# Two-layer latent and context backbone with four sequence mixers and gated FFN

A Trainium2 kernel in Tile, and a series of changes to it. Each change is traced through the code, then its result is given.

Each of the two layers computes modulation vectors in `ada`, normalises `x` in `norm_mod`, runs four mixers, merges them through gates into `acc`, and applies `out_proj` and `ffn` with residual additions into `x`. Most projections split each fp32 operand into `hi` and `lo` parts and accumulate three products in a PSUM bank, which VectorE or ScalarE then evacuates. `ada` is a generator that computes two 128-column blocks per step pair and writes two columns of the tile `mods[l]`; its steps are interleaved with the branch merges and the FFN loop. Tiles share tagged slot rings in SBUF and PSUM, while S5 data is re-laid out through DRAM tiles. Tile derives the waits between conflicting reads and writes from the order in which the code traces them.

## The inputs

The reference program's inputs, by name, type and shape:

~~~text
x: float32 [1, 512, 1024]
c: float32 [1, 1024]
ctx: float32 [1, 256, 1024]
c_ctx: float32 [1024]
w_ada: float32 [2, 1024, 6144]
b_ada: float32 [2, 6144]
norm1_g: float32 [2, 1024]
norm2_g: float32 [2, 1024]
w_in: float32 [2, 1024, 6432]
ssm_lam_re: float32 [2, 2, 16, 64]
ssm_lam_im: float32 [2, 2, 16, 64]
ssm_log_step: float32 [2, 2, 16]
ssm_b_re: float32 [2, 2, 16, 64, 16]
ssm_b_im: float32 [2, 2, 16, 64, 16]
ssm_c_re: float32 [2, 2, 16, 16, 64]
ssm_c_im: float32 [2, 2, 16, 16, 64]
ssm_d: float32 [2, 256]
ssm_w_glu: float32 [2, 256, 256]
lru_conv_w: float32 [2, 4, 256]
lru_conv_b: float32 [2, 256]
lru_wr: float32 [2, 2, 8, 32, 32]
lru_br: float32 [2, 2, 256]
lru_wi: float32 [2, 2, 8, 32, 32]
lru_bi: float32 [2, 2, 256]
lru_lam: float32 [2, 2, 256]
da_q_norm: float32 [2, 32]
da_k_norm: float32 [2, 32]
da_lam: float32 [2, 4, 32]
da_out_norm: float32 [2, 64]
gla_wa2: float32 [2, 2, 16, 128]
gla_ba: float32 [2, 2, 128]
gla_out_norm: float32 [2, 64]
w_branch: float32 [2, 4, 256, 1024]
w_out: float32 [2, 1024, 1024]
w_up: float32 [2, 1024, 5632]
ffn_conv_w: float32 [2, 3, 2816]
ffn_conv_b: float32 [2, 2816]
w_down: float32 [2, 2816, 1024]
~~~

## The kernel

This version passes the check below. Parts that the changes do not touch are left out, as marked.

~~~python
import math
from contextlib import ExitStack, nullcontext
import concourse.bass as bass
import concourse.tile as tile
from concourse import mybir
from concourse._compat import with_exitstack
F32 = mybir.dt.float32
F32R = mybir.dt.float32r
I32 = mybir.dt.int32
AF = mybir.ActivationFunctionType
ALU = mybir.AluOpType
AX = mybir.AxisListType
PSUM = bass.MemoryType.PSUM
DRAM = bass.MemoryType.DRAM
P = 128
D = 1024
KT = 8
NLAT = 512
NCTX = 256
T = NLAT + NCTX
DEPTH = 2
DFF = 2816
FT = DFF // P
EPS = 1e-6
LRU_C = 8.0
DA_HEAD = 32
GLA_DK = 32
NCH = T // 8
LN2_HI = 0.693145751953125
LN2_LO = 1.42860676533018e-06
TWO_PI = (6.28125, 0.0019350051879882812, 3.019916e-07)
MAGIC = 12582912.0
MIXER_FIRST = 1000000
PREP_LAST = 2000
DA_AHEAD = 2
EARLY = 6
VEC = (('b_ada', 48), ('norm1', 8), ('norm2', 8), ('ffn_w', 66), ('ffn_b', 22),
       ('lru_cw', 8), ('lru_cb', 2), ('lru_br', 4), ('lru_bi', 4), ('lru_lam', 4),
       ('q_g', 1), ('k_g', 1), ('da_out', 1), ('gla_ba', 2), ('gla_out', 1), ('da_lam', 4),
       ('lam_re', 16), ('lam_im', 16), ('log_step', 16))
VOFF = {}
NV = 0
for _n, _s in VEC:
    VOFF[_n] = (NV, _s)
    NV += _s
ORDER = ('x', 'cT', 'w_ada', 'w_in', 'w_v', 'w_ga', 'w_branch', 'w_out', 'w_up', 'w_down', 'vec',
         's5_b', 's5_c', 's5_d', 'w_glu', 'lru_w', 'gla_wa2', 'consts', 'masks', 'rope', 'cmask')
CONST = (('ident', 128), ('ones', 1), ('bo32', 128), ('bo64', 128), ('eye16', 16), ('sel', 2), ('hm', 4))
COFF = {}
NC = 0
for _n, _s in CONST:
    COFF[_n] = (NC, _s)
    NC += _s
def f32(ap):
    return ap.bitcast(F32)
@with_exitstack
def backbone(ctx, tc, xT, cT, w_ada, w_in, w_v, w_ga, w_branch, w_out, w_up, w_down, vec,
             s5_b, s5_c, s5_d, w_glu, lru_w, gla_wa2, consts, masks, rope, cmask, out, dbg=None):
    nc = tc.nc
    dbg = dbg or {}
    cpool = ctx.enter_context(tc.tile_pool(name="const", bufs=1))
    hp = ctx.enter_context(tc.tile_pool(name="hp", bufs=1))
    wp = ctx.enter_context(tc.tile_pool(name="wp", bufs=3))
    gp_ = ctx.enter_context(tc.tile_pool(name="gp", bufs=25))
    sp = ctx.enter_context(tc.tile_pool(name="sp", bufs=3))
    dp = ctx.enter_context(tc.tile_pool(name="dp", bufs=1, space=DRAM))
    psum = ctx.enter_context(tc.tile_pool(name="psum", bufs=1, space=PSUM))
    def X(name):
        return gp_.tile([P, T], F32, tag="xa", name=name, bufs=8)
    def Y(name, dt=F32):
        return gp_.tile([P, T], dt, tag="y", name=name, bufs=4)
    def Z(name, shape=None, dt=F32):
        return gp_.tile(shape or [P, T], dt, tag="z", name=name, bufs=8)
    def G(name, shape=None, dt=F32):
        return gp_.tile(shape or [P, T], dt, tag="m", name=name, bufs=8)
    def H(name, shape=None, dt=F32):
        return gp_.tile(shape or [P, 512], dt, tag="h", name=name, bufs=6)
    def Q(name, shape=None, dt=F32):
        return gp_.tile(shape or [P, 256], dt, tag="q", name=name, bufs=5)
    def S(name, n, dt=F32, bufs=2):
        return sp.tile([P, n], dt, tag=name, name=name, bufs=bufs)
    def PF(name):
        return psum.tile([P, 512], F32, tag="f", name=name, bufs=3)
    def PS(name):
        return psum.tile([P, 512], F32, tag="s", name=name, bufs=2)
    def P3(name):
        return psum.tile([P, 3, 512], F32, tag="w", name=name, bufs=1)
    def dump(name, ap):
        if name in dbg:
            n = ap.shape[1] if name[1:2] in "hx" or name[0] in "h" else ap.shape[1]
            if "1_" in name and name[0] != "h":
                n = NLAT
            nc.sync.dma_start(dbg[name][:, :n], ap[:, :n])
    c_raw = cpool.tile([P, KT, 2], F32, name="c_raw")
    nc.sync.dma_start(c_raw, cT)
    vt = [cpool.tile([P, NV], F32, name=f"vec{l}") for l in range(DEPTH)]
    for l in range(DEPTH):
        nc.sync.dma_start(vt[l], vec[l])
    cst = cpool.tile([P, NC], F32, name="cst")
    nc.sync.dma_start(cst, consts)
    def C(n):
        o, s = COFF[n]
        return cst[:, o:o + s]
    msk = cpool.tile([P, 2, P], I32, name="msk")
    ident = C('ident')
    epsc = cpool.tile([P, 1], F32, name="epsc")
    nc.vector.memset(epsc, EPS)
    tiny = cpool.tile([P, 1], F32, name="tiny")
    nc.vector.memset(tiny, 1e-30)
    def V(l, name):
        o, n = VOFF[name]
        return vt[l][:, o:o + n]
    cs = cpool.tile([P, KT, 32], F32, name="cs")
    nc.vector.memset(cs, 0.0)
    csig = cpool.tile([P, KT, 2], F32, name="csig")
# ... lines 116 to 118 left out
    for l in range(DEPTH):
        t = cpool.tile([P, 3, 4], F32, name=f"lru_s{l}")
# ... lines 121 to 133 left out
    LAT = (0, NLAT)
    CTX = (NLAT, T)
    last = [None]
    def load_raw(src, nk=KT, cols=P, tag="wraw"):
        t = wp.tile([P, nk, cols], F32, tag=tag, name="wraw", bufs=3)
        last[0] = nc.sync.dma_start(t, src).ins
        return t
    def after():
        return tc.issue_after(last[0])
    def load_split(src, nk=KT, cols=P):
        raw = load_raw(src, nk, cols)
        hi = wp.tile([P, nk, cols], F32R, tag="whi", name="whi", bufs=3)
        lo = wp.tile([P, nk, cols], F32R, tag="wlo", name="wlo", bufs=3)
        nc.scalar.copy(hi, raw)
        nc.vector.tensor_sub(lo, raw, f32(hi))
        return hi, lo
    def split(u, hi, lo, lo_t, hi_t, scale=None, eng=None):
        if scale is None:
            nc.scalar.copy(hi[:, lo_t:hi_t], u[:, lo_t:hi_t])
            nc.vector.tensor_sub(lo[:, lo_t:hi_t], u[:, lo_t:hi_t], f32(hi[:, lo_t:hi_t]))
        else:
            nc.scalar.activation(hi[:, lo_t:hi_t], u[:, lo_t:hi_t], AF.Copy, scale=scale)
            nc.vector.scalar_tensor_tensor(lo[:, lo_t:hi_t], u[:, lo_t:hi_t], scale, f32(hi[:, lo_t:hi_t]),
                                           op0=ALU.mult, op1=ALU.subtract)
    def proj(name, w, act, sg, use, c0=0, cut=None):
        whi, wlo = w
        n = len(act)
        for (a, b) in sg:
            ps = PF(name)
            step = cut or b - a
            for c in range(a, b, step):
                d = c + step
                for k in range(n):
                    hi, lo = act[k]
                    for (wt, x_, st, sp_) in ((whi, hi, k == 0, False), (whi, lo, False, False),
                                              (wlo, hi, False, k == n - 1)):
                        nc.tensor.matmul(ps[:, c - a:d - a], wt[:, k, c0:c0 + P], x_[:, c:d], start=st, stop=sp_)
            use(ps[:, 0:b - a], a, b)
    def proj_all(name, loads, act, parts, use, tail=2):
        n = len(loads)
        ws = {}
        for m in range(n - tail):
            w = load_split(*loads[m])
            proj(name, w, act, parts, lambda ps, a, b: use(m, ps, a, b))
        ws = [load_split(*loads[m]) for m in range(n - tail, n)]
        for pt in parts:
            for i, m in enumerate(range(n - tail, n)):
                proj(name, ws[i], act, [pt], lambda ps, a, b: use(m, ps, a, b))
    def proj_tok(l, which, h, name):
        vt_ = [Z(f"{name}{i}", [P, 3, 256]) for i in range(2)]
        w2 = [load_split(w_v[l, which][:, 4 * i:4 * i + 4, :], nk=4, cols=256) for i in range(2)]
        for tt in range(T // P):
            ps = PF("ps_v" + name)
            for k in range(KT):
                hi, lo = h[k]
                whi, wlo = w2[k // 4]
                for (a, wt, st, sp_) in ((hi, whi, k == 0, False), (lo, whi, False, False), (hi, wlo, False, k == KT - 1)):
                    nc.tensor.matmul(ps[:, 0:256], a[:, tt * P:(tt + 1) * P], wt[:, k % 4, :], start=st, stop=sp_)
            nc.scalar.copy(vt_[tt // 3][:, tt % 3, :], ps[:, 0:256])
        return vt_
    def mmf(name, terms, sg, use):
        for (a, b) in sg:
            ps = PS(name)
            for i, (lhsT, rhs) in enumerate(terms):
                nc.tensor.matmul(ps[:, 0:b - a], lhsT, rhs[:, a:b], start=i == 0, stop=i == len(terms) - 1)
            use(ps[:, 0:b - a], a, b)
    mods = [cpool.tile([P, 48, 2], F32, name=f"mod{l}") for l in range(DEPTH)]
    def ada(l, pairs, first=False):
        mod = mods[l]
        def close(pr, ps, sb, prev):
            if ps is None:
                ps = PF("ps_ac")
            for j in range(2):
                with tc.issue_after(prev) if prev is not None else nullcontext():
                    nc.tensor.matmul(ps[:, 2 * P + 2 * j:2 * P + 2 * j + 2], sb[:, j * P:(j + 1) * P], C('sel'),
                                     start=True, stop=True)
            b0 = pr // KT * 2 * KT + pr % KT
            b = slice(b0, b0 + KT + 1, KT)
            nc.vector.tensor_tensor(mod[:, b, :], ps[:, 2 * P:2 * P + 4].rearrange("p (a b) -> p a b", b=2),
                                    V(l, 'b_ada')[:, b].unsqueeze(2).broadcast_to([P, 2, 2]), op=ALU.add)
        pend = None
        for i, pr in enumerate(pairs):
            ps = PF("ps_ada")
            for j in range(2):
                raw = load_raw(w_ada[l, pr, j], nk=4, cols=2 * P, tag=("wraw", "whi", "wlo")[(2 * i + j) % 3] if first else "wraw")
                for g in range(4):
                    mi = nc.tensor.matmul(ps[32 * g:32 * g + 32, 0:2 * P], cs[:, 4 * j + g, :], raw[:, g, :],
                                          start=j == 0, stop=j == 1, tile_position=(0, 32 * g))
                if j == 0 and first:
                    yield mi.ins
            if first:
                sb = gp_.tile([P, 2 * P], F32, tag="gate", name="adas", bufs=2)
            else:
                sb = S("adas", 2 * P)
            nc.scalar.copy(sb, ps[:, 0:2 * P])
            if first:
                if pend is not None:
                    close(*pend, mi.ins)
                pend = (pr, ps, sb)
                yield mi.ins
            else:
                yield
                close(pr, ps, sb, None)
                yield
        if pend is not None:
            close(*pend, None)
    FIRST = range(KT)
    REST = range(KT, 3 * KT)
    def norm_mod(l, x, g, sh, sc, parts, marks=(None, None)):
        mod = mods[l]
        A = S("modA", 16)
        A3 = A.rearrange("p (k i) -> p k i", i=2)
        for k in range(KT):
            nc.vector.tensor_scalar(A3[:, k, :], mod[:, sc * KT + k, :], 1.0, g[:, k:k + 1], ALU.add, ALU.mult)
        res = []
        for k in range(KT):
            hi = hp.tile([P, T], F32R, tag=f"hh{k}", name="hi")
            lo = hp.tile([P, T], F32R, tag=f"hl{k}", name="lo")
            res.append((hi, lo))
        pn = P3("ps_n")
        acc = None
        for k in range(KT):
            sq = G("sq")
            for (a, b) in parts:
                nc.scalar.activation(sq[:, a:b], x[k][:, a:b], AF.Square)
                if acc is not None:
                    nc.vector.tensor_add(sq[:, a:b], acc[:, a:b], sq[:, a:b])
            acc = sq
            if k == KT - 1:
                warm = S("n_warm", 1)
                nc.scalar.activation(warm, sq[:, 0:1], AF.Sqrt)
        ms, rs, nw = S("n_ms", 6), S("n_rs", 6), S("n_nw", 6)
        pr = {}
        for i, (a, b) in enumerate(parts):
            t0, t1 = a // P, b // P
            pt = pn[:, 0, :] if i == 0 else PS("ps_n")
            for t in range(t0, t1):
                with tc.issue_after(marks[0]) if marks[0] is not None else nullcontext():
                    nc.tensor.matmul(pt[:, t:t + 1], acc[:, t * P:(t + 1) * P], C('ones'), start=True, stop=True)
            mv, rv, nv = ms[:, t0:t1], rs[:, t0:t1], nw[:, t0:t1]
            nc.vector.tensor_scalar(mv, pt[:, t0:t1], 1.0 / D, EPS, ALU.mult, ALU.add)
            nc.scalar.activation(rv, mv, AF.Sqrt)
            nc.vector.reciprocal(rv, rv)
            nc.vector.tensor_mul(nv, rv, rv)
            nc.vector.tensor_mul(nv, nv, mv)
            nc.vector.tensor_scalar(nv, nv, -0.5, 1.5, ALU.mult, ALU.add)
            nc.vector.tensor_mul(rv, rv, nv)
            pb = PS("ps_n") if i else None
            for t in range(t0, t1):
                pr[t] = (pb if i else pn[:, 1 + t // 4, :], (t - t0) % 4 * P)
                with tc.issue_after(marks[1]) if marks[1] is not None else nullcontext():
                    nc.tensor.matmul(pr[t][0][:, pr[t][1]:pr[t][1] + P], rs[:, t:t + 1].broadcast_to([P, P]), ident,
                                     start=True, stop=True)
        for (a, b) in parts:
            cuts = [(max(a, c), min(b, d), i) for i, (c, d) in enumerate((LAT, CTX)) if max(a, c) < min(b, d)]
            for k in range(KT):
                hi, lo = res[k]
                full = G("full")
                for (c, d, i) in cuts:
                    pb, o = pr[c // P]
                    nc.vector.tensor_mul(full[:, c:d], x[k][:, c:d], pb[:, o:o + d - c])
                    nc.scalar.activation(full[:, c:d], full[:, c:d], AF.Identity, scale=A3[:, k, i:i + 1],
                                         bias=mod[:, sh * KT + k, i:i + 1])
                nc.scalar.copy(hi[:, a:b], full[:, a:b])
                nc.vector.tensor_sub(lo[:, a:b], full[:, a:b], f32(hi[:, a:b]))
        return res
# ... lines 300 to 304 left out
        def use(ps, a, b):
            nc.scalar.activation(r[:, a:b], ps, AF.Ln, bias=epsc, scale=1.0 / n)
# ... lines 307 to 309 left out
    def exp_acc(dst, src, n):
# ... lines 311 to 323 left out
        nc.vector.scalar_tensor_tensor(dst, p, 1.0, ki.bitcast(F32), op0=ALU.add, op1=ALU.mult)
    def cmul(o_re, o_im, a_re, a_im, b_re, b_im, t1, t2, neg_im=False):
        tt = nc.vector.tensor_tensor
        tt(t1, a_re, b_re, op=ALU.mult)
# ... lines 328 to 333 left out
    for l in range(DEPTH):
        s5w.append(dict(
            win=dp.tile([2, 2, P, 8 * P], F32, name=f"s5win{l}"),
            wout=dp.tile([2, 2, P, 8 * P], F32, name=f"s5wout{l}"),
            k=dp.tile([2, P, 240], F32, name=f"s5k{l}"),
            ph=dp.tile([2, 2, P, 8 * NCH], F32, name=f"s5ph{l}"),
            r8=cpool.tile([P, 16], F32, name=f"s5r8{l}")))
    def first():
        return tc.high_priority(offset=MIXER_FIRST)
    def s5_prep(l):
        W = s5w[l]
# ... lines 345 to 367 left out
        pw = sp.tile([P, 2, 9, 16], F32, tag="p_pw", name="p_pw", bufs=1)
# ... lines 369 to 383 left out
        px = sp.tile([P, 2, 2, 16], F32, tag="p_px", name="p_px", bufs=1)
# ... lines 385 to 406 left out
        for d in range(2):
# ... lines 408 to 413 left out
            L = 1
# ... lines 415 to 431 left out
        for hf in range(2):
            kps = []
            for d in range(2):
# ... lines 435 to 454 left out
                ks = slice(None) if d == 0 else slice(None, None, -1)
                def pwb(ri, n, rev):
                    t = pw[:, ri, 0:n, o:o + 4]
                    t = t.rearrange("p k g -> p g k")
                    if rev:
                        t = t[:, :, ::-1]
                    return t
# ... lines 462 to 525 left out
    def s5_u(l, h, sg_all):
        ud = dp.tile([2, 8, 16, 8, NCH], F32, name=f"s5u{l}")
        for i in range(2):
            w = load_split(w_in[l, 0 * 2 + i])
            us = Z("us", [P, 8, NCH])
            def use(ps, a, b):
                nc.scalar.copy(us[:, :, a // 8:b // 8], ps.rearrange("p (j s) -> p s j", s=8))
            proj("ps_u", w, h, sg_all, use)
            nc.sync.dma_start(ud[i].rearrange("g c s j -> (g c) (s j)"), us.rearrange("p s j -> p (s j)"))
        return ud
    def s5_mix(l, ud, lat_only):
        W = s5w[l]
        e = NLAT if lat_only else T
        nj = e // 8
        U = [Z(f"U{i}", [P, 8, NCH]) for i in range(2)]
        for i in range(2):
            nc.sync.dma_start(U[i], ud[i].rearrange("g c s j -> (c s) g j"))
        yd = dp.tile([2, 8, 16, 2, 4, NCH], F32, name=f"s5y{l}")
# ... lines 544 to 549 left out
        def pair(name):
            t = G(name, [P, 2, 4, NCH])
            return t, t[:, 0], t[:, 1]
        def states(hf, d):
            phs, cph, sph = pair("phs")
            for ri in range(2):
                nc.sync.dma_start(fl(phs[:, ri]), W['ph'][d, ri][:, hf * 384:hf * 384 + 384])
            vs = []
            for ri in range(2):
                wt = H("win")
                nc.sync.dma_start(wt, W['win'][d, ri, :, hf * 512:hf * 512 + 512].rearrange("(k c) q -> c k q", k=8))
                ps = PS("ps_v")
                for g in range(4):
                    for g2 in range(2):
                        gi = (hf * 4 + g) * 2 + g2
                        nc.tensor.matmul(ps[64 * g2:64 * g2 + 64, g * NCH:(g + 1) * NCH],
                                         wt[:, g * P + 64 * g2:g * P + 64 * g2 + 64],
                                         U[gi // 8][:, gi % 8, :], start=True, stop=True)
                vs.append(ps[:, 0:4 * NCH].rearrange("p (g n) -> p g n", n=NCH))
            yield
            _, x_r, x_i = pair("X")
            _, t1, dec = pair("s5t")
            for (dst, a, b, op) in ((x_r, 0, 1, ALU.add), (x_i, 1, 0, ALU.subtract)):
                for (m, j) in pieces[d]:
                    v.tensor_tensor(dst[:, :, m], cph[:, :, m], vs[a][:, :, j], op=ALU.mult)
                    v.tensor_tensor(t1[:, :, m], sph[:, :, m], vs[b][:, :, j], op=ALU.mult)
                v.memset(t1[:, :, 0:1], 0.0)
                v.memset(dst[:, :, 0:1], 0.0)
                v.tensor_tensor(dst, dst, t1, op=op)
            o = d * 8 + hf * 4
            v.tensor_copy(dec, W['r8'][:, o:o + 4].unsqueeze(2).broadcast_to([P, 4, NCH]))
            v.memset(dec[:, :, 0:1], 0.0)
            yield
            v.tensor_tensor_scan(fl(x_r), fl(dec), fl(x_r), 0.0, ALU.mult, ALU.add)
            v.tensor_tensor_scan(fl(x_i), fl(dec), fl(x_i), 0.0, ALU.mult, ALU.add)
            _, hr, hi = pair("Hs")
            for (dst, a, b, op) in ((hr, x_r, x_i, ALU.subtract), (hi, x_i, x_r, ALU.add)):
                v.tensor_tensor(t1, cph, a, op=ALU.mult)
                v.tensor_tensor(dec, sph, b, op=ALU.mult)
                for (j, m) in outs[d]:
                    v.tensor_tensor(dst[:, :, j], t1[:, :, m], dec[:, :, m], op=op)
            yield
            return hr, hi
        def readout(hf, hs):
            wo = []
            for d in range(2):
                for ri in range(2):
                    wt = H("wout")
                    nc.sync.dma_start(wt, W['wout'][d, ri, :, hf * 512:hf * 512 + 512])
                    wo.append(wt)
            toep = []
            for g in range(4):
                tt_ = Q("toep", [P, 2, P])
                for g2 in range(2):
                    kv = W['k'][hf, g * 32 + g2 * 16:g * 32 + g2 * 16 + 16, 7 * 16:7 * 16 + P]
                    kv = bass.AP(kv.tensor, kv.offset, [kv.ap[0], (-16, 8), kv.ap[1]])
                    nc.sync.dma_start(tt_[:, g2, :], kv)
                toep.append(tt_)
            py = [PS("ps_y") for _ in range(2)]
            prev = [None, None]
            for g in range(4):
                for g2 in range(2):
                    gi = (hf * 4 + g) * 2 + g2
                    q = slice(64 * g2, 64 * g2 + 64)
                    pv = py[g2][:, g * NCH:(g + 1) * NCH]
                    with (tc.issue_after(prev[g2]) if prev[g2] is not None else nullcontext()):
                        for d in (1, 0):
                            for ri in range(2):
                                nc.tensor.matmul(pv, wo[d * 2 + ri][q, g * P:(g + 1) * P], hs[d][ri][q, g, :],
                                                 start=d == 1 and ri == 0, stop=False)
                        mi = nc.tensor.matmul(pv, toep[g][:, g2, :], U[gi // 8][:, gi % 8, :], start=False, stop=True)
                    prev[g2] = mi.ins
            ysb = G("ysb", [P, 2, 4, NCH])
            for g2 in range(2):
                nc.scalar.copy(ysb[:, g2, :, :nj], py[g2][:, 0:4 * NCH].rearrange("p (g n) -> p g n", n=NCH)[:, :, :nj])
            nc.sync.dma_start(yd[hf].rearrange("t c a g j -> (t c) (a g) j")[:, :, :nj],
                              ysb.rearrange("p a g j -> p (a g) j")[:, :, :nj])
            yield
        h0 = [None, None]
        h1 = [None, None]
        for d in range(2):
            h0[d] = yield from states(0, d)
        h1[0] = yield from states(1, 0)
        yield from readout(0, h0)
        h1[1] = yield from states(1, 1)
        yield from readout(1, h1)
        zs = []
        for i in range(2):
            yf = G("yf", [P, 8, NCH])
            nc.sync.dma_start(yf[:, :, :nj], yd[i].rearrange("t c a g j -> (c a g) t j")[:, :, :nj])
            z = G("s5z")
            nc.scalar.activation(z[:, :e].rearrange("p (j t) -> p t j", t=8), yf[:, :, :nj], AF.Gelu_apprx_tanh)
            zs.append(z)
        wg = H("wglu", [P, 2, 256])
        nc.sync.dma_start(wg, w_glu[l])
        sg = [LAT] if lat_only else [LAT, CTX]
        res = []
        for m in range(2):
            t = G("s5t")
            def use(ps, a, b):
                nc.scalar.activation(t[:, a:b], ps, AF.Tanh, scale=0.5)
            mmf("ps_glu", [(wg[:, k, m * P:(m + 1) * P], zs[k]) for k in range(2)], sg, use)
            v.scalar_tensor_tensor(t[:, :e], t[:, :e], 1.0, zs[m][:, :e], op0=ALU.add, op1=ALU.mult)
            hi, lo = Y("yhi", dt=F32R), Y("ylo", dt=F32R)
            split(t, hi, lo, 0, e, scale=0.5)
            res.append((hi, lo))
            yield
        return res
    def lru_in(l, h, sg_all, sg):
        v = nc.vector
        e = sg[-1][1]
        cw, cb = V(l, 'lru_cw'), V(l, 'lru_cb')
        xcs, gys = [], []
        for i in range(2):
            w = load_split(w_in[l, 2 + i])
            xc = Z("xc")
            def use(ps, a, b):
                nc.scalar.activation(xc[:, a:b], ps, AF.Identity, scale=cw[:, i * 4 + 2:i * 4 + 3], bias=cb[:, i:i + 1])
                for k, off in ((0, -2), (1, -1), (3, 1)):
                    lo_, hi_ = max(a, a - off), min(b, b - off)
                    v.scalar_tensor_tensor(xc[:, lo_:hi_], ps[:, lo_ + off - a:hi_ + off - a],
                                           cw[:, i * 4 + k:i * 4 + k + 1], xc[:, lo_:hi_], op0=ALU.mult, op1=ALU.add)
            proj("ps_lx", w, h, sg_all, use)
            xcs.append(xc)
        for i in range(2):
            w = load_split(w_in[l, 4 + i])
            gy = Z("gy")
            proj("ps_ly", w, h, sg, lambda ps, a, b: nc.scalar.activation(gy[:, a:b], ps, AF.Gelu_apprx_tanh))
            gys.append(gy)
        return xcs, gys
    def lru_mix(l, xcs, gys, lat_only):
        v = nc.vector
        e = NLAT if lat_only else T
        hsc, hbr, hbi = lru_s[l]
        res = []
        for i in range(2):
            hsum = None
            for d in range(2):
                c = d * 2 + i
                wt = sp.tile([P, 2, P], F32, tag="lruw", name="lruw", bufs=2)
                nc.sync.dma_start(wt, lru_w[l, d, i])
                tr, ti, a, th = G("tr"), G("ti"), G("la"), G("lth")
                dst = (tr, ti)
                bb_ = (hbr, hbi)
                for j in range(2):
                    pw_ = PS("ps_ri")
                    nc.tensor.matmul(pw_, wt[:, j, :], xcs[i][:, 0:NLAT], start=True, stop=True)
                    nc.scalar.activation(dst[j][:, 0:NLAT], pw_, AF.Tanh, scale=0.5, bias=bb_[j][:, c:c + 1])
                pw_ = PS("ps_ri")
                for j in range(2):
                    nc.tensor.matmul(pw_[:, j * NCTX:(j + 1) * NCTX], wt[:, j, :], xcs[i][:, NLAT:T], start=True, stop=True)
                for j in range(2):
                    nc.scalar.activation(dst[j][:, NLAT:T], pw_[:, j * NCTX:(j + 1) * NCTX], AF.Tanh, scale=0.5,
                                         bias=bb_[j][:, c:c + 1])
                nc.scalar.activation(th, tr, AF.Tanh, scale=hsc[:, c:c + 1], bias=hsc[:, c:c + 1])
                nc.scalar.activation(a, tr, AF.Exp, scale=hsc[:, c:c + 1], bias=hsc[:, c:c + 1])
                nc.scalar.activation(tr, a, AF.Square)
                v.scalar_tensor_tensor(th, tr, 1.0, th, op0=ALU.add, op1=ALU.mult)
                nc.scalar.activation(th, th, AF.Sqrt, scale=-0.25, bias=tiny)
                v.scalar_tensor_tensor(ti, ti, 1.0, xcs[i], op0=ALU.add, op1=ALU.mult)
                v.tensor_mul(ti, ti, th)
                hh = G("lh")
                if d == 0:
                    v.tensor_tensor_scan(hh[:, NLAT:T], a[:, NLAT:T], ti[:, NLAT:T], 0.0, ALU.mult, ALU.add)
                    v.tensor_tensor_scan(hh[:, 0:NLAT], a[:, 0:NLAT], ti[:, 0:NLAT], hh[:, T - 1:T], ALU.mult, ALU.add)
                    hsum = hh
                else:
                    v.tensor_tensor_scan(hh[:, ::-1], a[:, ::-1], ti[:, ::-1], 0.0, ALU.mult, ALU.add)
                    v.tensor_add(hsum[:, :e], hsum[:, :e], hh[:, :e])
                yield
            v.tensor_mul(hsum[:, :e], hsum[:, :e], gys[i][:, :e])
            hi, lo = Y("yhi", dt=F32R), Y("ylo", dt=F32R)
            split(hsum, hi, lo, 0, e)
            res.append((hi, lo))
            yield
        return res
    def da_qk(l, h, i, sg_all, sg):
        qk = []
        for which, base, s_ in (("q", 6, sg), ("k", 8, sg_all)):
# ... lines 729 to 733 left out
    def da_prep(l, i, qk, sg, qgs, rp):
        v = nc.vector
        stk = []
        for which, z, s_, gain in (("q", qk[0], sg, qgs), ("k", qk[1], [LAT, CTX], V(l, 'k_g'))):
# ... lines 738 to 748 left out
            dd = dp.tile([4, 2, 32, T], F32, name=f"dstk{l}{i}{which}")
# ... lines 750 to 753 left out
    def da_stack(stk, hh, sg):
# ... lines 755 to 769 left out
        return res
    def da_mix(l, qks, vt_, lat_only):
        v = nc.vector
        e = NLAT if lat_only else T
# ... lines 774 to 863 left out
    def da_out(l, o, og, e, sg):
        r = group_rstd(o, C('bo64'), 64, sg, "do")
        nc.vector.scalar_tensor_tensor(o[:, :e], o[:, :e], og, r[:, :e], op0=ALU.mult, op1=ALU.mult)
        hi, lo = Y("yhi", dt=F32R), Y("ylo", dt=F32R)
        split(o, hi, lo, 0, e)
        return hi, lo
    def gla_in(l, h, sg_all, sg):
        e = sg[-1][1]
        ga = Z("ga")
        w = load_raw(w_ga[l], cols=32)
        for (a, b) in sg_all:
            ps = PF("ps_ga")
            for k in range(KT):
                hi, lo = h[k]
                g = k % 4
                q = slice(32 * g, 32 * g + 32)
                for x_, st, sp_ in ((hi, k < 4, False), (lo, False, k >= 4)):
                    nc.tensor.matmul(ps[q, 0:b - a], w[:, k, :], f32(x_)[:, a:b], start=st, stop=sp_, tile_position=(0, 32 * g))
            nc.scalar.copy(ga[:, a:b], ps[:, 0:b - a])
        w = load_split(w_in[l, 12])
        q = Z("gq")
        proj("ps_gq", w, h, sg, lambda ps, a, b: nc.scalar.activation(q[:, a:b], ps, AF.Copy, scale=GLA_DK ** -0.5))
        w = load_split(w_in[l, 13])
        k = Z("gk")
        proj("ps_gk", w, h, sg_all, lambda ps, a, b: nc.scalar.copy(k[:, a:b], ps))
        vt_ = proj_tok(l, 1, h, "gv")
        sgs = []
        for i in range(2):
            w = load_split(w_in[l, 16 + i])
            t = Z("gsg")
            def use(ps, a, b):
                nc.scalar.activation(t[:, a:b], ps, AF.Tanh, scale=0.5)
                nc.vector.scalar_tensor_tensor(t[:, a:b], t[:, a:b], 1.0, ps, op0=ALU.add, op1=ALU.mult)
            proj("ps_gg", w, h, sg, use)
            sgs.append(t)
        return ga, q, k, vt_, sgs
    def gla_mix(l, ga, q, k, vt_, sgs, lat_only):
# ... lines 901 to 912 left out
            def use(ps, a, b):
                nc.scalar.activation(t[:, a:b], ps, AF.Abs, bias=ba[:, d:d + 1])
                v.tensor_scalar(m[:, a:b], ps, ba[:, d:d + 1], 0.0, ALU.add, ALU.min)
# ... lines 916 to 965 left out
        def scores(tt):
            As = []
            for d in range(2):
# ... lines 969 to 975 left out
                A = H("gA")
# ... lines 977 to 1027 left out
        return res
    def drain(gen):
        while True:
            try:
                next(gen)
            except StopIteration as s:
                return s.value
    def chain(*gens):
        for g in gens:
            yield from g
    def zipgen(main, fill, n):
        for _ in main:
            for _ in range(n):
                next(fill, None)
            yield
    def weave(main, fill, n=1, flush=True):
        val = None
        while True:
# ... lines 1046 to 1056 left out
    def gate(l, b, m, h, sg, t):
        w = load_split(w_in[l, 18 + b * 8 + m])
        proj("ps_g", w, h, sg, lambda ps, a, b: nc.scalar.activation(t[:, a:b], ps, AF.Tanh, scale=0.5))
        return t
    def merge_branch(l, b, h, y, acc, sg, first, gates=()):
        v = nc.vector
        wb = None
        for m in range(KT):
# ... lines 1065 to 1068 left out
            else:
                t = gate(l, b, m, h, sg, gp_.tile([P, T], F32, tag="gate", name="gate", bufs=2))
            if first:
                acc.append(X("acc"))
            def use(ps, a, b):
                dst = acc[m] if first else t
                v.scalar_tensor_tensor(dst[:, a:b], t[:, a:b], 1.0, ps, op0=ALU.add, op1=ALU.mult)
                if not first:
                    v.tensor_add(acc[m][:, a:b], acc[m][:, a:b], t[:, a:b])
            proj("ps_p", wb, y, sg, use, c0=(m % 4) * P)
            yield
    def out_proj(l, acc, x, sg, parts):
        e = sg[-1][1]
        hs = []
        for k in range(KT):
            hi = hp.tile([P, T], F32R, tag=f"hh{k}", name="hi")
            lo = hp.tile([P, T], F32R, tag=f"hl{k}", name="lo")
            split(acc[k], hi, lo, 0, e, scale=0.5)
            hs.append((hi, lo))
        def use(m, ps, a, b):
            i = 0 if a < NLAT else 1
            nc.vector.scalar_tensor_tensor(x[m][:, a:b], ps, mods[l][:, 2 * KT + m, i:i + 1], x[m][:, a:b],
                                           op0=ALU.mult, op1=ALU.add)
        proj_all("ps_wo", [(w_out[l, m],) for m in range(KT)], hs, parts, use)
    def ffn(l, h, x, sg, side):
        e = sg[-1][1]
        v = nc.vector
        groups = [(0, 6), (6, 12), (12, 17), (17, 22)]
        cw, cb = V(l, 'ffn_w'), V(l, 'ffn_b')
        for (f0, f1) in groups:
            us = []
            for f in range(f0, f1):
                wg = load_split(w_up[l, f, 1])
                y = Y("fy")
                def use(ps, a, b):
                    n = b - a
                    nc.scalar.activation(y[:, a:b], ps, AF.Identity, scale=cw[:, f * 3 + 1:f * 3 + 2], bias=cb[:, f:f + 1])
                    v.scalar_tensor_tensor(y[:, a + 1:b], ps[:, 0:n - 1], cw[:, f * 3:f * 3 + 1],
                                           y[:, a + 1:b], op0=ALU.mult, op1=ALU.add)
                    v.scalar_tensor_tensor(y[:, a:b - 1], ps[:, 1:n], cw[:, f * 3 + 2:f * 3 + 3],
                                           y[:, a:b - 1], op0=ALU.mult, op1=ALU.add)
                proj("ps_fg", wg, h, sg, use, cut=256 if f == 0 else None)
                nc.scalar.activation(y[:, :e], y[:, :e], AF.Gelu_apprx_tanh)
                wa = load_split(w_up[l, f, 0])
                proj("ps_fa", wa, h, sg, lambda ps, a, b: v.tensor_mul(y[:, a:b], ps, y[:, a:b]))
                hi, lo = Z("uhi", dt=F32R), G("ulo", dt=F32R)
                split(y, hi, lo, 0, e)
                us.append((hi, lo))
                side()
            def use(m, ps, a, b):
                i = 0 if a < NLAT else 1
                v.scalar_tensor_tensor(x[m][:, a:b], ps, mods[l][:, 5 * KT + m, i:i + 1], x[m][:, a:b],
                                       op0=ALU.mult, op1=ALU.add)
            proj_all("ps_fd", [(w_down[l, m][:, f0:f1, :], f1 - f0) for m in range(KT)], us, sg, use,
                     2 if f1 == FT else 0)
    def mixer(gen):
        with tc.high_priority(offset=MIXER_FIRST):
            return drain(gen)
    x = [X(f"x{k}") for k in range(KT)]
    for k in range(KT):
        nc.sync.dma_start(x[k], xT[k])
    nc.sync.dma_start(msk, masks)
    prep = s5_prep(0)
    next(prep)
    marks = list(ada(0, FIRST, True))
    sg_all = [LAT, CTX]
    for l in range(DEPTH):
        lat_only = l == DEPTH - 1
        sg = [LAT] if lat_only else sg_all
        if l == 0:
            h = norm_mod(l, x, V(l, 'norm1'), 0, 1, [(0, T)], (marks[3], marks[5]))
        else:
            with first():
                h = norm_mod(l, x, V(l, 'norm1'), 0, 1, sg_all)
        for k in range(KT):
            dump(f"h{l}_{k}", f32(h[k][0]))
        if l == 0:
            xd = xT
        else:
            xd = dp.tile([KT, P, T], F32, name="x_spill")
            for k in range(KT):
                nc.gpsimd.dma_start(xd[k][:, :NLAT], x[k][:, :NLAT])
        if l == 0:
            with tc.high_priority(offset=-PREP_LAST):
                drain(prep)
        rest = ada(l, REST)
        acc = []
        li = lru_in(l, h, sg_all, sg)
        yl = mixer(lru_mix(l, *li, lat_only))
        ud = s5_u(l, h, sg_all)
        gi = gla_in(l, h, sg_all, sg)
        yg = mixer(gla_mix(l, *gi, lat_only))
        ys = mixer(s5_mix(l, ud, lat_only))
        drain(zipgen(merge_branch(l, 1, h, yl, acc, sg, True), rest, 1))
        qk0 = da_qk(l, h, 0, sg_all, sg)
        dv = proj_tok(l, 0, h, "dv")
        qk1 = da_qk(l, h, 1, sg_all, sg)
        yd_ = mixer(da_mix(l, (qk0, qk1), dv, lat_only))
        drain(zipgen(merge_branch(l, 3, h, yg, acc, sg, False), rest, 1))
        drain(zipgen(merge_branch(l, 0, h, ys, acc, sg, False), rest, 1))
        early = [gate(l, 2, m, h, sg, H("gate")) for m in range(EARLY if lat_only else 0)]
        drain(zipgen(merge_branch(l, 2, h, yd_, acc, sg, False, early), rest, 1))
        drain(rest)
        for nm, yy in (("yb", yl), ("yd", yg), ("yc", yd_), ("ya", ys)):
            for i in range(2):
                dump(f"{nm}{l}_{i}", f32(yy[i][0]))
        e = sg[-1][1]
        x = [X(f"x{k}") for k in range(KT)]
        with after():
            for k in range(KT):
                nc.sync.dma_start(x[k][:, :e], xd[k][:, :e])
        parts = [(0, 256), (256, NLAT)] if lat_only else sg_all
        out_proj(l, acc, x, sg, parts)
        for k in range(KT):
            dump(f"xm{l}_{k}", x[k])
        with first():
            h = norm_mod(l, x, V(l, 'norm2'), 3, 4, parts)
        if l + 1 < DEPTH:
            nxt = ada(l + 1, FIRST)
            side = lambda: next(nxt, None)
            with tc.high_priority(offset=-PREP_LAST):
                drain(s5_prep(l + 1))
        else:
            side = lambda: None
        ffn(l, h, x, sg, side)
        for k in range(KT):
            dump(f"xo{l}_{k}", x[k])
    for k in range(KT):
        nc.sync.dma_start(out[k], x[k][:, :NLAT])
OUT_SHAPE = (KT, P, NLAT)
def constants():
    import numpy as np
    f = np.float32
    c = {}
# ... lines 1203 to 1208 left out
    col = np.tile(np.arange(64), NLAT // 64).astype(f)
# ... lines 1210 to 1224 left out
def pack(inp):
    import numpy as np
    g = {k: np.asarray(v) for k, v in inp.items()}
    L = DEPTH
    A = {}
    tok = np.concatenate([g['x'][0], g['ctx'][0]], axis=0)
    A['xT'] = tok.T.reshape(KT, P, T)
    A['cT'] = np.stack([g['c'][0], g['c_ctx']], axis=-1).reshape(KT, P, 2).transpose(1, 0, 2)
    def blk(w, cols=P):
        _, K, Cc = w.shape
        return w.reshape(L, K // P, P, Cc // cols, cols).transpose(0, 3, 2, 1, 4)
    A['w_ada'] = g['w_ada'].reshape(L, 2, 4, P, 3, 2, KT, P).transpose(0, 4, 6, 1, 3, 2, 5, 7).reshape(L, 24, 2, P, 4, 2 * P)
    wi = g['w_in']
    f = np.arange(256).reshape(2, 8, 16)
    py = f.reshape(2, 4, 2, 16).transpose(0, 3, 2, 1).reshape(-1)
    A['w_in'] = blk(np.concatenate([wi[:, :, :2304], wi[:, :, 2336:]], axis=2))
    A['w_v'] = np.stack([blk(wi[:, :, 1280:1536], 256)[:, 0], blk(wi[:, :, 1792:2048], 256)[:, 0]], axis=1)
    A['w_ga'] = blk(wi[:, :, 2304:2336], 32)[:, 0]
    wb = g['w_branch'].copy()
    wb[:, 0] = wb[:, 0][:, py]
    A['w_branch'] = wb.reshape(L, 4, 2, P, 2, 512).transpose(0, 1, 4, 3, 2, 5)
    A['w_out'] = blk(g['w_out'])
    A['w_up'] = g['w_up'].reshape(L, KT, P, 2, FT, P).transpose(0, 4, 3, 2, 1, 5)
    A['w_down'] = blk(g['w_down'])
    def fm(v):
        return v.reshape(L, -1, P).transpose(0, 2, 1)
    def rep(v):
        return np.tile(v, (1, P // v.shape[1]))[:, :, None]
    def s5v(v):
        return v.reshape(L, 2, 8, P).transpose(0, 3, 1, 2).reshape(L, P, 16)
    lam4 = np.zeros((L, P, 4), np.float32)
    lam4[:, :32] = g['da_lam'].transpose(0, 2, 1)
    parts = {
        'b_ada': fm(g['b_ada']), 'norm1': fm(g['norm1_g']), 'norm2': fm(g['norm2_g']),
        'ffn_w': g['ffn_conv_w'].transpose(0, 2, 1).reshape(L, FT, P, 3).transpose(0, 2, 1, 3).reshape(L, P, 66),
        'ffn_b': fm(g['ffn_conv_b']),
        'lru_cw': g['lru_conv_w'].transpose(0, 2, 1).reshape(L, 2, P, 4).transpose(0, 2, 1, 3).reshape(L, P, 8),
        'lru_cb': fm(g['lru_conv_b']), 'lru_br': fm(g['lru_br'].reshape(L, -1)),
        'lru_bi': fm(g['lru_bi'].reshape(L, -1)), 'lru_lam': fm(g['lru_lam'].reshape(L, -1)),
        'q_g': rep(g['da_q_norm']), 'k_g': rep(g['da_k_norm']), 'da_out': rep(g['da_out_norm']),
        'gla_ba': g['gla_ba'].transpose(0, 2, 1), 'gla_out': rep(g['gla_out_norm']), 'da_lam': lam4,
# ... lines 1266 to 1269 left out
    def s5m(re, im):
        z = np.stack([re, im], axis=2)
        z = z.reshape(L, 2, 2, 2, 4, 2, 64, 16)
        return z.transpose(0, 1, 3, 5, 6, 2, 4, 7).reshape(L, 2, 2, P, 2, 4, 16)
    A['s5_b'] = s5m(g['ssm_b_re'], g['ssm_b_im'])
    A['s5_c'] = s5m(g['ssm_c_re'].transpose(0, 1, 2, 4, 3), g['ssm_c_im'].transpose(0, 1, 2, 4, 3))
    d = g['ssm_d'].reshape(L, 8, 2, 1, 16)
    A['s5_d'] = np.broadcast_to(d, (L, 8, 2, 16, 16)).reshape(L, 2, P, 16).transpose(0, 2, 1, 3)
    A['w_glu'] = g['ssm_w_glu'][:, py][:, :, py].reshape(L, 2, P, 256).transpose(0, 2, 1, 3)
    lw = np.zeros((L, 2, 2, P, 2, P), np.float32)
# ... lines 1280 to 1287 left out
    A['gla_wa2'] = np.tile(wa, (1, 4, 1, 1))
    A['consts'], A['masks'], A['rope'], A['cmask'] = constants()
    return {k: np.ascontiguousarray(v) for k, v in A.items()}
def kernel(**inputs):
# ... lines 1292 to 1299 left out
    for name, a in packed.items():
        arrays[f"in_{name}_dram"] = a
        args.append(nc.dram_tensor(f"in_{name}_dram", a.shape, _mybir.dt.from_np(a.dtype), kind="ExternalInput").ap())
    o = nc.dram_tensor("out_0_dram", OUT_SHAPE, F32, kind="ExternalOutput").ap()
# ... lines 1304 to 1309 left out
~~~

## The check

Each version is built for the chip and then run in the instruction-level simulator with its race detector on. The run must end, and the outputs must be finite and agree with the reference within bounds. A version can fail by a data race (a PSUM bank conflict among them), a semaphore race, a deadlock, NaN or inf, wrong values, a read of memory that it has not written, or a refusal by the build. The simulator fills memory that was never written with NaN and refuses most reads of bytes that still belong to an earlier tile. Tile gives a tile its slot at its first write; tiles of one tag take their slots in the order in which the code first writes them, while other ready work may be reordered; a deadlock over slots is found when the kernel is built.

## Change 1, to the kernel above

~~~diff
--- before.py
+++ after.py
@@ -38,6 +38,8 @@
        ('lru_cw', 8), ('lru_cb', 2), ('lru_br', 4), ('lru_bi', 4), ('lru_lam', 4),
        ('q_g', 1), ('k_g', 1), ('da_out', 1), ('gla_ba', 2), ('gla_out', 1), ('da_lam', 4),
        ('lam_re', 16), ('lam_im', 16), ('log_step', 16))
+PAIRS = ([(k, KT + k) for k in range(KT)] + [(2 * KT + k, 2 * KT + k + 1) for k in range(0, KT, 2)]
+         + [(3 * KT + k, 4 * KT + k) for k in range(KT)] + [(5 * KT + k, 5 * KT + k + 1) for k in range(0, KT, 2)])
 VOFF = {}
 NV = 0
 for _n, _s in VEC:
@@ -238,7 +240,8 @@
         if pend is not None:
             close(*pend, None)
     FIRST = range(KT)
-    REST = range(KT, 3 * KT)
+    REST = range(KT, 20)
+    LAST = range(20, 24)
     def norm_mod(l, x, g, sh, sc, parts, marks=(None, None)):
         mod = mods[l]
         A = S("modA", 16)
@@ -1233,7 +1236,8 @@
     def blk(w, cols=P):
         _, K, Cc = w.shape
         return w.reshape(L, K // P, P, Cc // cols, cols).transpose(0, 3, 2, 1, 4)
-    A['w_ada'] = g['w_ada'].reshape(L, 2, 4, P, 3, 2, KT, P).transpose(0, 4, 6, 1, 3, 2, 5, 7).reshape(L, 24, 2, P, 4, 2 * P)
+    wa = g['w_ada'].reshape(L, 2, 4, P, 6 * KT, P)[:, :, :, :, np.array(PAIRS).reshape(-1)].reshape(L, 2, 4, P, 24, 2, P)
+    A['w_ada'] = wa.transpose(0, 4, 1, 3, 2, 5, 6).reshape(L, 24, 2, P, 4, 2 * P)
     wi = g['w_in']
     f = np.arange(256).reshape(2, 8, 16)
     py = f.reshape(2, 4, 2, 16).transpose(0, 3, 2, 1).reshape(-1)
~~~

The change adds a `PAIRS` table, packs `w_ada` in that order, ends `REST` at 20 and defines `LAST` for the remaining four pairs. Two things are to be checked: whether the `mod` columns that `close` writes for each `pr` are those that `PAIRS` packs there, and whether every column of `mods[l]` is written before `norm_mod`, `out_proj` or `ffn` reads it.

`close` still computes `b0 = pr // KT * 2 * KT + pr % KT` and writes columns `b0` and `b0 + 8`. For `pr` 0 to 7 these are `k` and `8 + k`, the blocks `PAIRS` holds there. For `pr` 8, `PAIRS` packs blocks 16 and 17, while `close` writes columns 16 and 24. From `pr` 8 on, values therefore land in wrong columns, and a wrong value by itself stops nothing before outputs are compared.

In layer 0, `ada(0, FIRST, True)` writes columns 0 to 15. `rest = ada(l, REST)` now covers `pr` 8 to 19: pairs 8 to 15 write columns 16 to 31, and pairs 16 to 19 write 32 to 35 and 40 to 43. After `drain(rest)`, columns 36 to 39 and 44 to 47 of `mods[0]` are still unwritten.

`out_proj` reads columns 16 to 23, which are written. The second `norm_mod` has `sc` equal to 4 and reads `mod[:, sc * KT + k, :]`. At `k` equal to 4 that is column 36, so the layer reads unwritten SBUF before `ffn` reaches column 44 and before any output exists to compare.

Verdict: it reads memory that it has not written, or goes out of bounds.

Result: the version read memory that it had not written, or went out of bounds.

~~~text
RuntimeError: Attempt to read data for sbuf tensor mod0_111 (id: 17) accessed memory that's uninitialized
~~~

## Change 2, to the kernel above

~~~diff
--- before.py
+++ after.py
@@ -595,15 +595,15 @@
             for d in range(2):
                 for ri in range(2):
                     wt = H("wout")
-                    nc.sync.dma_start(wt, W['wout'][d, ri, :, hf * 512:hf * 512 + 512])
+                    nc.gpsimd.dma_start(wt, W['wout'][d, ri, :, hf * 512:hf * 512 + 512])
                     wo.append(wt)
             toep = []
-            for g in range(4):
-                tt_ = Q("toep", [P, 2, P])
-                for g2 in range(2):
+            for g2 in range(2):
+                tt_ = H("toep", [P, 4, P])
+                for g in range(4):
                     kv = W['k'][hf, g * 32 + g2 * 16:g * 32 + g2 * 16 + 16, 7 * 16:7 * 16 + P]
-                    kv = bass.AP(kv.tensor, kv.offset, [kv.ap[0], (-16, 8), kv.ap[1]])
-                    nc.sync.dma_start(tt_[:, g2, :], kv)
+                    kv = bass.AP(kv.tensor, kv.offset, [(-16, 8)] + list(kv.ap))
+                    nc.gpsimd.dma_start(tt_[:, g, :].rearrange("(s c) q -> s c q", c=16), kv)
                 toep.append(tt_)
             py = [PS("ps_y") for _ in range(2)]
             prev = [None, None]
@@ -611,37 +611,29 @@
                 for g2 in range(2):
                     gi = (hf * 4 + g) * 2 + g2
                     q = slice(64 * g2, 64 * g2 + 64)
-                    pv = py[g2][:, g * NCH:(g + 1) * NCH]
+                    pv = py[g2][:, g * NCH:g * NCH + nj]
                     with (tc.issue_after(prev[g2]) if prev[g2] is not None else nullcontext()):
                         for d in (1, 0):
                             for ri in range(2):
-                                nc.tensor.matmul(pv, wo[d * 2 + ri][q, g * P:(g + 1) * P], hs[d][ri][q, g, :],
+                                nc.tensor.matmul(pv, wo[d * 2 + ri][q, g * P:(g + 1) * P], hs[d][ri][q, g, :nj],
                                                  start=d == 1 and ri == 0, stop=False)
-                        mi = nc.tensor.matmul(pv, toep[g][:, g2, :], U[gi // 8][:, gi % 8, :], start=False, stop=True)
+                        mi = nc.tensor.matmul(pv, toep[g2][:, g, :], U[gi // 8][:, gi % 8, :nj], start=False, stop=True)
                     prev[g2] = mi.ins
             ysb = G("ysb", [P, 2, 4, NCH])
             for g2 in range(2):
                 nc.scalar.copy(ysb[:, g2, :, :nj], py[g2][:, 0:4 * NCH].rearrange("p (g n) -> p g n", n=NCH)[:, :, :nj])
-            nc.sync.dma_start(yd[hf].rearrange("t c a g j -> (t c) (a g) j")[:, :, :nj],
-                              ysb.rearrange("p a g j -> p (a g) j")[:, :, :nj])
+            nc.gpsimd.dma_start(yd[hf].rearrange("t c a g j -> (t c) (a g) j")[:, :, :nj],
+                                ysb.rearrange("p a g j -> p (a g) j")[:, :, :nj])
             yield
-        h0 = [None, None]
-        h1 = [None, None]
-        for d in range(2):
-            h0[d] = yield from states(0, d)
-        h1[0] = yield from states(1, 0)
-        yield from readout(0, h0)
-        h1[1] = yield from states(1, 1)
-        yield from readout(1, h1)
         zs = []
         for i in range(2):
             yf = G("yf", [P, 8, NCH])
-            nc.sync.dma_start(yf[:, :, :nj], yd[i].rearrange("t c a g j -> (c a g) t j")[:, :, :nj])
+            nc.gpsimd.dma_start(yf[:, :, :nj], yd[i].rearrange("t c a g j -> (c a g) t j")[:, :, :nj])
             z = G("s5z")
             nc.scalar.activation(z[:, :e].rearrange("p (j t) -> p t j", t=8), yf[:, :, :nj], AF.Gelu_apprx_tanh)
             zs.append(z)
         wg = H("wglu", [P, 2, 256])
-        nc.sync.dma_start(wg, w_glu[l])
+        nc.gpsimd.dma_start(wg, w_glu[l])
         sg = [LAT] if lat_only else [LAT, CTX]
         res = []
         for m in range(2):
~~~

The change moves several `s5_mix` transfers to `nc.gpsimd`, regroups `toep` by `g2` in `H` tiles, narrows the readout matmuls to `nj`, and removes the lines that drive `states` and `readout`. Two things are to be checked: whether the partition order of `toep` matches that of `U`, and whether every `yd` element that the `yf` loads read has been written.

The `U` load uses `"g c s j -> (c s) g j"`, so row (c, s) sits at partition c * 8 + s. The new `toep` load views its tile as `"(s c) q -> s c q"` with `c=16`, which aims at partition s * 16 + c. Row c = 0, s = 1 is then at 1 in `U` and 16 in `toep`, and the matmul contracts by partition. The Trainium skill's page "DMA: Bandwidth & Descriptors" adds that a non-leading SBUF dimension stepping partitions is mis-addressed. Both faults lie inside `readout`.

`readout` contains `yield`, so its body runs only when its generator is driven. The store into `yd[hf]` stands in that body. The lines `yield from readout(0, h0)` and `yield from readout(1, h1)` are deleted, and control goes from the definition to `zs = []`.

In layer 0, `nj` is 96, so the first `yf` load reads all of `yd[0]`, a fresh DRAM tile without its store. The simulator filled it with NaN, and the load takes in nothing else. The `toep` faults are never reached.

Verdict: it produces NaN or inf.

Result: the version produced NaN or inf.

~~~text
NonfiniteError: s5y0_2493 has 98304 nan elements, 100%
~~~

## Change 3, to the kernel above

~~~diff
--- before.py
+++ after.py
@@ -34,10 +34,15 @@
 PREP_LAST = 2000
 DA_AHEAD = 2
 EARLY = 6
+FILL1 = 1
+PREP_EARLY = 6
+FILL2 = 2
 VEC = (('b_ada', 48), ('norm1', 8), ('norm2', 8), ('ffn_w', 66), ('ffn_b', 22),
        ('lru_cw', 8), ('lru_cb', 2), ('lru_br', 4), ('lru_bi', 4), ('lru_lam', 4),
        ('q_g', 1), ('k_g', 1), ('da_out', 1), ('gla_ba', 2), ('gla_out', 1), ('da_lam', 4),
        ('lam_re', 16), ('lam_im', 16), ('log_step', 16))
+PAIRS = ([(k, KT + k) for k in range(KT)] + [(2 * KT + k, 2 * KT + k + 1) for k in range(0, KT, 2)]
+         + [(3 * KT + k, 4 * KT + k) for k in range(KT)] + [(5 * KT + k, 5 * KT + k + 1) for k in range(0, KT, 2)])
 VOFF = {}
 NV = 0
 for _n, _s in VEC:
@@ -207,8 +212,8 @@
                 with tc.issue_after(prev) if prev is not None else nullcontext():
                     nc.tensor.matmul(ps[:, 2 * P + 2 * j:2 * P + 2 * j + 2], sb[:, j * P:(j + 1) * P], C('sel'),
                                      start=True, stop=True)
-            b0 = pr // KT * 2 * KT + pr % KT
-            b = slice(b0, b0 + KT + 1, KT)
+            b0, b1 = PAIRS[pr]
+            b = slice(b0, b1 + 1, b1 - b0)
             nc.vector.tensor_tensor(mod[:, b, :], ps[:, 2 * P:2 * P + 4].rearrange("p (a b) -> p a b", b=2),
                                     V(l, 'b_ada')[:, b].unsqueeze(2).broadcast_to([P, 2, 2]), op=ALU.add)
         pend = None
@@ -238,7 +243,8 @@
         if pend is not None:
             close(*pend, None)
     FIRST = range(KT)
-    REST = range(KT, 3 * KT)
+    REST = range(KT, 20)
+    LAST = range(20, 24)
     def norm_mod(l, x, g, sh, sc, parts, marks=(None, None)):
         mod = mods[l]
         A = S("modA", 16)
@@ -1153,6 +1159,9 @@
                 drain(prep)
         rest = ada(l, REST)
         acc = []
+        if l > 0:
+            for _ in range(FILL1):
+                next(rest)
         li = lru_in(l, h, sg_all, sg)
         yl = mixer(lru_mix(l, *li, lat_only))
         ud = s5_u(l, h, sg_all)
@@ -1183,14 +1192,14 @@
             dump(f"xm{l}_{k}", x[k])
         with first():
             h = norm_mod(l, x, V(l, 'norm2'), 3, 4, parts)
+        nxt = chain(ada(l, LAST), *([ada(l + 1, FIRST)] if l + 1 < DEPTH else []))
+        for _ in range(FILL2):
+            next(nxt)
         if l + 1 < DEPTH:
-            nxt = ada(l + 1, FIRST)
-            side = lambda: next(nxt, None)
             with tc.high_priority(offset=-PREP_LAST):
                 drain(s5_prep(l + 1))
-        else:
-            side = lambda: None
-        ffn(l, h, x, sg, side)
+        ffn(l, h, x, sg, lambda: next(nxt, None))
+        drain(nxt)
         for k in range(KT):
             dump(f"xo{l}_{k}", x[k])
     for k in range(KT):
@@ -1233,7 +1242,8 @@
     def blk(w, cols=P):
         _, K, Cc = w.shape
         return w.reshape(L, K // P, P, Cc // cols, cols).transpose(0, 3, 2, 1, 4)
-    A['w_ada'] = g['w_ada'].reshape(L, 2, 4, P, 3, 2, KT, P).transpose(0, 4, 6, 1, 3, 2, 5, 7).reshape(L, 24, 2, P, 4, 2 * P)
+    wa = g['w_ada'].reshape(L, 2, 4, P, 6 * KT, P)[:, :, :, :, np.array(PAIRS).reshape(-1)].reshape(L, 2, 4, P, 24, 2, P)
+    A['w_ada'] = wa.transpose(0, 4, 1, 3, 2, 5, 6).reshape(L, 24, 2, P, 4, 2 * P)
     wi = g['w_in']
     f = np.arange(256).reshape(2, 8, 16)
     py = f.reshape(2, 4, 2, 16).transpose(0, 3, 2, 1).reshape(-1)
~~~

The change regroups the modulation pairs by `PAIRS`, defers four of them to `LAST`, and steps `rest` and `nxt` ahead by `FILL1` and `FILL2`. Two things are to be checked: whether `close` writes the `mod` columns that `pack` placed in each pair, and whether all `mod` columns from `5 * KT` are written before the first `proj_all` in `ffn` reads them.

`pack` selects the 48 column blocks in `PAIRS` order and regroups them as 24 pairs of two, so `w_ada[l, pr, j]` holds blocks `PAIRS[pr]`. `close` takes `b0, b1 = PAIRS[pr]` and writes `slice(b0, b1 + 1, b1 - b0)`. For (0, 8) the slice gives columns 0 and 8; for (16, 17) it gives 16 and 17. Writer and packing therefore agree. `REST`, pairs 8 to 19, covers columns 16 to 39, and `drain(rest)` completes them before `out_proj` reads 16 to 23 and the second `norm_mod` reads 24 to 39.

`LAST`, pairs 20 to 23, covers columns 40 to 47. Outside the `first` path each pair yields twice, once after its matmuls and copy and once after `close`, so four pairs take eight steps. `FILL2` takes two. The first FFN group is `(0, 6)`, and `side()` runs once per `f`, adding six.

Step eight closes pair 23 before the first `proj_all` reads `mods[l][:, 5 * KT + m, i:i + 1]`. Each bare `next` meets a generator with steps left: 24 in `rest`, at least eight in `nxt`. `drain(nxt)` after `ffn` closes whatever remains of `ada(1, FIRST)` before layer 1 reads columns 0 to 15 of `mods[1]`. After the `FILL1` step pair 8 holds a `PF` slot, but its `close` needs no new slot, so it can run before any tile that waits for that one.

Verdict: it passes the check.

Result: the version passed the check.
